# A change to a kernel

A Trainium2 kernel in raw Bass. Each change is traced through the code before it is run; then its result is given, and at the end why.

## The inputs

From the reference program:

~~~python
D_MODEL = 1024
BATCH = 1
SEQ = 2048
DEPTH = 1
GRID_W = 64
CTX_LEN = 256
N_HEADS = 8
N_KV_HEADS = 2
HEAD_DIM = 64
WINDOW = 128
BLOCK = 128
ROPE_BASE = 10000.0
M_HEADS = 4
M_DIM = 128
CHUNK = 128
CONV_W = 3
ATT_WIDTH = N_HEADS * HEAD_DIM
KV_WIDTH = N_KV_HEADS * HEAD_DIM
M_WIDTH = M_HEADS * M_DIM
MIX_WIDTH = ATT_WIDTH + M_WIDTH
IN_SPLITS = (ATT_WIDTH, KV_WIDTH, KV_WIDTH, M_WIDTH, M_WIDTH, M_WIDTH, M_WIDTH, 4 * M_HEADS)
IN_COLS = sum(IN_SPLITS)
N_EXPERTS = 16
EXPERT_FF = 512
CAPACITY = 2
EPS = 1e-6
NEG = -1e30
f32 = jnp.float32
D_MIX = D_MODEL
ATTN_HEADS = 4
QK_NOPE_DIM = 128
QK_ROPE_DIM = 64
QK_HEAD_DIM = QK_NOPE_DIM + QK_ROPE_DIM
V_HEAD_DIM = 128
ATTN_WIDTH = ATTN_HEADS * V_HEAD_DIM
Q_LORA_RANK = 256
KV_LORA_RANK = 128
ROPE_THETA = 10000.0
Q_BLOCK = 128
LRU_WIDTH = D_MIX - ATTN_WIDTH
LRU_HEADS = 4
LRU_BLOCK = LRU_WIDTH // LRU_HEADS
CONV_WIDTH = 4
LRU_C = 8.0
IN_PROJ_WIDTH = Q_LORA_RANK + KV_LORA_RANK + QK_ROPE_DIM + 2 * LRU_WIDTH
def setup_inputs(seed=0):
    out = dict(first_inputs(seed))
    for name, value in second_inputs(seed + 1).items():
        if name != "x":
            out[name + "_2"] = value
    return out
def setup_inputs(seed=0):
    import zlib
    import numpy as np
    out = dict(_drawn_inputs(seed))
    spreads = {}
    factors = {'norm1_w': 5.118,
     'norm2_w': 6.051,
     'q_norm_w': 8.0,
     'k_norm_w': 8.0,
     'sink': 8.0,
     'mlstm_norm_w': 5.51,
     'norm1_g_2': 3.895,
     'q_a_norm_2': 8.0,
     'kv_a_norm_2': 11.626,
     'q_norm_2': 8.0,
     'k_norm_2': 8.0,
     'lru_ba_2': 64.0,
     'lru_bx_2': 48.728,
     'attn_out_norm_2': 31.2,
     'lru_out_norm_2': 28.024,
     'b_router_group_2': 38.792,
     'b_router_expert_2': 45.272,
     'conv_b_2': 8.0,
     'norm2_g_2': 8.0}
    for name, (base, spread) in spreads.items():
        noise = np.random.default_rng([zlib.crc32(name.encode()), seed]).standard_normal(out[name].shape)
        drawn = base * np.exp(spread * noise) if base else spread * noise
        out[name] = __import__('jax').numpy.asarray(drawn.astype(out[name].dtype))
    for name, factor in factors.items():
        out[name] = (out[name] * factor).astype(out[name].dtype)
    return out
~~~

## The kernel

This version passes the check below. Parts that the changes do not touch are left out, as marked.

~~~python
from contextlib import ExitStack
import concourse.bass as bass
import numpy as np
from concourse import mybir
F32 = mybir.dt.float32
BF16 = mybir.dt.bfloat16
I32 = mybir.dt.int32
U32 = mybir.dt.uint32
ALU = mybir.AluOpType
ACT = mybir.ActivationFunctionType
AX = mybir.AxisListType.X
P = 128
D = 1024
# ... lines 14 to 19 left out
BANK = 512
HEADS, KV_HEADS, HEAD = 8, 2, 64
ATT_W, KV_W = HEADS * HEAD, KV_HEADS * HEAD
M_HEADS, M_DIM = 4, 128
# ... lines 24 to 39 left out
    def __init__(self, engine, sem, turn=0, per=0, first=0):
        self.engine, self.sem, self.base, self.n = engine, sem, turn * per + first, 0
# ... lines 42 to 45 left out
class Stage:
# ... lines 47 to 55 left out
    def sb(self, name, shape, dt=F32):
        return self.stack.enter_context(self.nc.sbuf_tensor(f"{self.name}_{name}", shape, dt))
    def ps(self, name, shape, dt=F32):
        return self.stack.enter_context(self.nc.psum_tensor(f"{self.name}_{name}", shape, dt))
    def sem(self, name):
        self.sems.append(self.nc.alloc_semaphore(f"{self.name}_{name}"))
        return self.sems[-1]
# ... lines 63 to 94 left out
class SecondModulation:
    UNITS = Modulation.TURNS * KD
    RING, LENT = 10, 3
    def __init__(self, nc, stack, w_ada):
# ... lines 99 to 101 left out
        self.landed = [nc.alloc_semaphore(f"mod2_landed{j}") for j in range(self.RING)]
# ... lines 103 to 110 left out
    def join(self, s, results, K, vector, b_ada, norms, rows_out, banks):
        self.K, self.vector, self.b_ada, self.norms, self.rows_out, self.banks = K, vector, b_ada, norms, rows_out, banks
        self.cols, *self.scales = results
        self.c = s.sb("mod_c", [P, KD, Modulation.QUAD])
        self.b = s.sb("mod_b", [P, Modulation.TURNS, BANK])
        self.row = s.sb("mod_row", [P, Modulation.TURNS, BANK])
        self.norm_w = s.sb("mod_norm_w", [P, 2, KD])
        names = ("cleared", "small_in", "silued", "made", "added", "turned", "copied", "scaled", "stored")
        (self.cleared, self.small_in, self.silued, self.made, self.added, self.turned, self.copied, self.scaled,
         self.stored) = (s.sem("mod_" + n) for n in names)
        self.SMALL = 16 * (1 + Modulation.ACROSS + 2)
    def clear(self, pool):
        pool.memset(self.c[:, :, :], 0.0).then_inc(self.cleared, 1)
    def load_small(self, sp):
        sp.wait_ge(self.cleared, 1)
        sp.dma_start(self.c[:, :, 0], self.vector, allow_slow_non_contiguous=True).then_inc(self.small_in, 16)
        Q = Modulation.QUAD
# ... lines 128 to 136 left out
    def product(self, pe, n):
        Q = Modulation.QUAD
# ... lines 139 to 157 left out
    def finish(self, dve):
        dve.wait_ge(self.turned, 1)
        A = Modulation.ACROSS
        for g in range(Modulation.TURNS):
            dve.tensor_copy(self.cols[:, g * 16:(g + 1) * 16, 0].rearrange("p (j q) -> p j q", j=A),
                            self.banks[g].rearrange("p (q j r) -> p j q r", q=BANK // P, j=A)[:, :, :, 0]).then_inc(self.copied, 1)
        dve.wait_ge(self.copied, Modulation.TURNS)
        for n in range(2):
            dve.scalar_tensor_tensor(out=self.scales[n][:, :, 0], in0=self.cols[:, 8 + 24 * n:16 + 24 * n, 0], scalar=1.0,
                                     in1=self.norm_w[:, n, :], op0=ALU.add, op1=ALU.mult).then_inc(self.scaled, 1)
        dve.wait_ge(self.scaled, 2)
    def put(self, sp):
        sp.wait_ge(self.added, Modulation.TURNS)
        A, Q = Modulation.ACROSS, Modulation.QUAD
# ... lines 172 to 176 left out
class FirstWeights:
    def __init__(self, nc, stack, w_in, x_rows):
# ... lines 179 to 181 left out
        self.x_landed = [nc.alloc_semaphore(f"inp1_x_landed{j}") for j in range(2)]
# ... lines 183 to 193 left out
def first_modulation(nc, K, results, c, vectors, w_mod, b_mod, norm1, first_weights):
    A, Q = Modulation.ACROSS, Modulation.QUAD
    NV = len(vectors)
    cols, scale1 = results[0], results[1]
    with Stage(nc, "mod1") as s:
# ... lines 199 to 206 left out
        cleared, small_in, silued, made, added, turned, copied, scaled = (s.sem(n) for n in names)
# ... lines 208 to 267 left out
class LateModulation:
    PARTS = 2
    def __init__(self, nc, s, results, c, w_mod, b_mod, norm2, rows_out):
        self.cols, self.scale2, self.c = results[0], results[2], c
# ... lines 272 to 323 left out
    def finish(self, dve):
        dve.wait_ge(self.copied, self.PARTS)
        dve.scalar_tensor_tensor(out=self.scale2[:, :, 0], in0=self.cols[:, 32:40, 0], scalar=1.0, in1=self.norm_w[:, :],
                                 op0=ALU.add, op1=ALU.mult).then_inc(self.scaled, 1)
        dve.wait_ge(self.scaled, 1)
# ... lines 329 to 334 left out
def first_projection(nc, K, groups, first_weights, late_mod, rope, q_norm, k_norm, taps, tm_out, qT_out, kT_out, conv_out, tm_k,
                     gate_rows):
    TB, G, D2 = 2, 256, M_DIM
    w, x, x_landed = first_weights.w, first_weights.x, first_weights.x_landed
    n_cols, fm_lo, tm_chunks = w.shape[2], 768, TM1
    H, W, KEEP = HEADS + KV_HEADS, ATT_W + KV_W, ATT_W + 128
# ... lines 341 to 347 left out
    L = G + 2
# ... lines 349 to 827 left out
class OutWeights:
    def __init__(self, nc, stack, name, w_out, halves, first_place):
        self.nc, self.stack, self.name, self.view = nc, stack, name, w_out.rearrange("(k p) n -> p k n", p=P)
        self.half, self.ahead = [first_place], halves
        self.landed = [nc.alloc_semaphore(f"{name}_landed{h}") for h in range(2)]
        for h in range(1, halves):
            self.add(stack)
    def add(self, stack):
        self.half.append(stack.enter_context(self.nc.sbuf_tensor(f"{self.name}{len(self.half)}", [P, KD // 2, D], F32)))
# ... lines 837 to 846 left out
class OutRows:
    def __init__(self, nc, stack, name, layer, n_logits, rows_in, h_back, mo_rows, turned_in, x_in, norm_w, w_router, gate_row,
                 x_rows=None, gate_landed=None):
        def tile(part, shape):
            return stack.enter_context(nc.sbuf_tensor(f"{name}_{part}", shape, F32))
# ... lines 852 to 860 left out
        self.gr = tile("gr", [P, D]) if x_rows is None else x_rows[:, 1, :]
        self.nw_landed, self.wr_landed = (nc.alloc_semaphore(f"{name}_{part}_landed") for part in ("nw", "wr"))
        self.gr_landed = gate_landed or nc.alloc_semaphore(f"{name}_gr_landed")
        self.mix_landed, self.direct_landed, self.x_landed = (
            [nc.alloc_semaphore(f"{name}_{part}_landed{j}") for j in range(2)] for part in ("mix", "direct", "x"))
# ... lines 866 to 893 left out
class SharedRows:
    def __init__(self, nc):
# ... lines 896 to 899 left out
        self.gate_landed = nc.alloc_semaphore("first_expert_gate_landed")
# ... lines 901 to 911 left out
class ChunkRows:
    def __init__(self, nc, stack, tm_k, tm1):
# ... lines 914 to 917 left out
        self.landed = nc.alloc_semaphore("ml_kv_landed")
# ... lines 919 to 923 left out
def window_attention(nc, K, tm1, qT, kT, sink, att_out, chunk_rows, gate_rows, b_gates, steps, leaving):
# ... lines 925 to 930 left out
    with Stage(nc, "att") as s:
# ... lines 932 to 1104 left out
        def _(dve):
# ... lines 1106 to 1124 left out
            def body(n, j):
# ... lines 1126 to 1137 left out
                dve.wait_ge(summed, n * 2 + 1)
                dve.reciprocal(sums[:, j, :], sums[:, j, :]).then_inc(summed, 1)
                dve.wait_ge(summed, n * 2 + 2)
# ... lines 1141 to 1190 left out
class StepGates:
    PARTS = 3
    def __init__(self, nc, stack):
        n = ROWS // P
        self.cols = stack.enter_context(nc.sbuf_tensor("ml_cols", [P, 5, 2, n, M_HEADS], F32))
        self.rows = stack.enter_context(nc.sbuf_tensor("ml_rows", [self.PARTS * 2 * n, BANK], BF16))
        self.pick = stack.enter_context(nc.sbuf_tensor("ml_pick", [self.PARTS * 2 * n, 2 * n], BF16))
        self.landed = nc.alloc_semaphore("ml_rows_landed")
class GateColumns:
    NC, H = ROWS // P, M_HEADS
    W = NC * H
    def __init__(self, nc, s, K, g, b_gates, banks, steps):
        NC, H, W = self.NC, self.H, self.W
        self.K, self.g, self.b_gates = K, g, b_gates
        self.bg = s.sb("g_bg", [P, 16])
        self.cols, self.steps = steps.cols, steps
# ... lines 1207 to 1222 left out
        self.part = s.sb("g_part", [W, 3, 2, P], BF16)
# ... lines 1224 to 1227 left out
        (self.landed, self.built, self.dch, self.shrunk, self.exped, self.logged, self.forgot, self.summed, self.r_ready,
         self.rowed, self.scanned, self.backed, self.kept, self.turned, self.topped, self.argued, self.all_exped,
         self.mx_ready, self.mx_rowed, self.neg_ready, self.placed, self.parted) = (s.sem("g_" + n) for n in names)
# ... lines 1231 to 1235 left out
    def give_rows(self, sp):
        for k in range(3):
            sp.wait_ge(self.parted, 2 * k + 1)
# ... lines 1239 to 1258 left out
    def part_rows(self, pool):
        neg, rest, part, parted = self.neg, self.rest, self.part, self.parted
        pool.wait_ge(self.neg_ready, 1)
        left = neg[:, :, :]
        for k in range(3):
            pool.tensor_copy(part[:, k, :, :], left).then_inc(parted, 1)
            if k < 2:
                pool.wait_ge(parted, 2 * k + 1)
                pool.tensor_tensor(rest[:, k, :, :], left, part[:, k, :, :], ALU.subtract).then_inc(parted, 1)
                pool.wait_ge(parted, 2 * k + 2)
                left = rest[:, k, :, :]
    def products(self, pe):
        K, W, flat = self.K, self.W, self.flat
        f, turn, pm, dg, back, mx, cols = self.f, self.order, self.pm, self.dg, self.back, self.mx, self.cols
        psB, psR, psP, psM, psN = self.psB, self.psR, self.psP, self.psM, self.psN
        forgot, summed, built, r_ready, rowed, scanned = (self.forgot, self.summed, self.built, self.r_ready, self.rowed,
# ... lines 1275 to 1283 left out
        mm.then_inc(summed, 1)
# ... lines 1285 to 1303 left out
    def exponents(self, act):
        K, W, t, neg, arg, cols, psR = self.K, self.W, self.t, self.neg, self.arg, self.cols, self.psR
# ... lines 1306 to 1318 left out
    def chain(self, dve):
        K, g, NC, H, W, flat = self.K, self.g, self.NC, self.H, self.W, self.flat
        bg, f, t, b, tot, pm, dg, back, top = self.bg, self.f, self.t, self.b, self.tot, self.pm, self.dg, self.back, self.top
        ma, mb, mx, mend, arg, cols = self.ma, self.mb, self.mx, self.mend, self.arg, self.cols
        psB, psR, psP, psM, psN = self.psB, self.psR, self.psP, self.psM, self.psN
        dch, landed, shrunk, logged, forgot, summed = self.dch, self.landed, self.shrunk, self.logged, self.forgot, self.summed
# ... lines 1325 to 1335 left out
        for d in range(2):
            dve.tensor_tensor(t[:, d, :, :], f[:, d, :, :], t[:, d, :, :], ALU.subtract).then_inc(shrunk, 1)
        dve.wait_ge(logged, 1)
        dve.tensor_tensor(f[:, :, :, :], f[:, :, :, :], t[:, :, :, :], ALU.subtract).then_inc(forgot, 1)
        dve.wait_ge(summed, 1)
        dve.tensor_copy(b[:, :, :, :].rearrange("p d n h -> p (d n h)"), psB[:, 0, 0:2 * W])
        ch.done(dve.tensor_copy(tot[:, :, :, :].rearrange("p d n h -> p (d n h)"), psB[:, 1, 0:2 * W]))
        for d in range(2):
            dve.tensor_tensor(cols[:, 0, d, :, :], g[:, :, 8 * d:8 * d + 4], b[:, d, :, :], ALU.subtract).then_inc(r_ready, 1)
# ... lines 1345 to 1378 left out
def mlstm(nc, K, fm, chunk_rows, steps, h_out, out_weights, leaving, load_gate_row):
# ... lines 1380 to 1385 left out
    with Stage(nc, "ml") as s:
# ... lines 1387 to 1406 left out
        cols, rows, pick = steps.cols, steps.rows, steps.pick
# ... lines 1408 to 1422 left out
        def bank(ps, h):
            return ps[:, h // 2, (h % 2) * E1:(h % 2 + 1) * E1]
# ... lines 1425 to 1445 left out
        def _(pool):
# ... lines 1447 to 1468 left out
            for n, to in enumerate((wk_first, wk)):
                weigh_context(pool, 2 * n + 1, to).then_inc(c_weighted_back, 1)
# ... lines 1471 to 1478 left out
        def _(pe):
            pe.wait_ge(chunk_rows.landed, chunk_rows.ALL)
            def grow_context(x):
# ... lines 1482 to 1484 left out
                for h in range(H):
                    pe.matmul(bank(psC, h), wk_first[:, x, h, :], v[:, chunk(x), h, :], start=True, stop=False)
                    mm = pe.matmul(bank(psC, h), wk[:, x, h, :], v[:, chunk(2 + x), h, :], start=False, stop=True)
                mm.then_inc(grown, 1)
            def grow(u):
# ... lines 1490 to 1492 left out
                for h in range(H):
                    mm = pe.matmul(bank(psC, h), wk[:, u % 2, h, :], v[:, c, h, :], start=True, stop=True)
# ... lines 1495 to 1515 left out
            def read_state(u):
# ... lines 1517 to 1520 left out
                for h in range(H):
                    mm = pe.matmul(bank(psQ, h), q[:, chunk(u) - SKIP, h, :], C[:, u % 2, h, :], start=True, stop=True)
                mm.then_inc(read, 1)
            def values(u):
# ... lines 1525 to 1529 left out
                for h in range(H):
                    mm = pe.matmul(bank(psN, h), Wt[:, u % 2, h, :], v[:, c, h, :], start=True, stop=True)
# ... lines 1532 to 1543 left out
        def _(act):
# ... lines 1545 to 1552 left out
            def decay(u):
# ... lines 1554 to 1557 left out
                for h in range(H):
                    ins = act.activation(tmp[:, u % 2, h, :], bank(psQ, h), ACT.Copy, scale=col(1, u)[:, h:h + 1])
# ... lines 1560 to 1576 left out
        def _(dve):
# ... lines 1578 to 1599 left out
            def update(u):
                dve.wait_ge(grown, u - U0 + 3)
                dve.wait_ge(read, u - U0 + 1)
                for h in range(H):
                    ins = dve.scalar_tensor_tensor(out=C[:, u % 2, h, :], in0=C[:, u % 2, h, :], scalar=col(4, u)[:, h:h + 1],
                                                   in1=bank(psC, h), op0=ALU.mult, op1=ALU.add)
                ins.then_inc(updated, 1)
            dve.wait_ge(chunk_rows.landed, chunk_rows.ALL)
            for n, to in enumerate((wk_first, wk)):
                weigh_context(dve, 2 * n, to).then_inc(c_weighted, 1)
# ... lines 1610 to 1625 left out
class RowChoice:
    def __init__(self, nc, s, name, first, last, last_logits, picks):
# ... lines 1628 to 1634 left out
        self.e, self.out_g, self.oh = (s.sb(f"{name}_{part}", [P, T, E]) for part in ("e", "out_g", "oh"))
        self.landed, self.made, self.dch, self.exp_in, self.exped, self.chosen = (
            s.sem(f"{name}_{part}") for part in ("landed", "made", "dch", "exp_in", "exped", "chosen"))
# ... lines 1638 to 1655 left out
    def add_bias(self, dve):
# ... lines 1657 to 1662 left out
        dve.tensor_tensor(self.gp[:, :, :], lg[:, :, 0:G], self.over(gs[:, 0, :], G), ALU.subtract).then_inc(self.exp_in, 1)
        self.count = ch.n
    def choose_group(self, dve):
# ... lines 1666 to 1675 left out
        ch.done(dve.scalar_tensor_tensor(out=e[:, :, :], in0=out_g[:, :, :], scalar=-NEG, in1=self.lg[:, :, G:G + E],
                                         op0=ALU.mult, op1=ALU.add))
        ch.done(dve.tensor_reduce(gs[:, 2, :], e[:, :, :], AX, ALU.max))
        dve.tensor_tensor(e[:, :, :], e[:, :, :], self.over(gs[:, 2, :], E), ALU.subtract).then_inc(self.exp_in, 1)
# ... lines 1680 to 1690 left out
        ch.done(dve.scalar_tensor_tensor(out=e[:, :, :], in0=oh[:, :, :], scalar=-4.0, in1=e[:, :, :], op0=ALU.mult, op1=ALU.add))
# ... lines 1692 to 1697 left out
    def exponent(self, act, n):
        act.wait_ge(self.exp_in, n + 1)
        to = (self.gp, self.e)[n]
        act.activation(to[:, :, :], to[:, :, :], ACT.Exp).then_inc(self.exped, 1)
def out_projection(nc, name, K, layer, rows, make_rows, out_weights, scale2, shift2, n_logits, x_out, xn_out, logits_out, direct_rows,
                   mix_rows, ring=None, picks=None):
    NT = SEQ // P
    PAIRS = NT // 2
    NG = M_HEADS if layer == 1 else 1
# ... lines 1707 to 1713 stand in the diff
    with Stage(nc, name) as s:
        if len(out_weights.half) == 1:
            out_weights.add(s.stack)
        rows = rows or make_rows(s.stack)
        wr, nw, gr, mix, h2, x, mixT = rows.wr, rows.nw, rows.gr, rows.mix, rows.h2, rows.x, rows.mixT
        xo = s.sb("xo", [P, 2, D])
        part = s.sb("part", [P, 4, BANK])
# ... lines 1721 to 1725 left out
        W = rows.column_group
# ... lines 1727 to 1729 left out
        left = s.sb("left", [P, 3, KH, P])
        right = ring.lent() if ring else s.sb("right", [P, 3, KH * BANK])
        t1, t2, t4 = (right[:, n, :].rearrange("p (k n) -> p k n", k=KH) for n in range(3))
        early_choice = RowChoice(nc, s, "early", 0, EARLY_ROWS, logits_out, picks) if picks else None
        psM = s.ps("psM", [P, BANK])
        psO = s.ps("psO", [P, 2, 2, BANK])
        psX = s.ps("psX", [P, 2, BANK])
        psL = s.ps("psL", [P, BANK])
        nw_landed, wr_landed, gr_landed = rows.nw_landed, rows.wr_landed, rows.gr_landed
        mix_landed, direct_landed, x_landed = rows.mix_landed, rows.direct_landed, rows.x_landed
# ... lines 1740 to 1749 stand in the diff
        w_direct, w_normed = out_weights.half[direct // 4], out_weights.half[normed // 4]
        direct_weights_landed, normed_weights_landed = out_weights.landed[direct // 4], out_weights.landed[normed // 4]
        cols = [slice(h * BANK, (h + 1) * BANK) for h in range(2)]
        def slot(t):
            return t % 4
        def direct_of(t):
            return mixT[:, slot(t), direct:direct + KH, :]
        def normed_of(t):
            return mixT[:, slot(t), normed:normed + KH, :]
        def nth(t):
            return 16 * (t // 2 + 1)
        def bank(q, i):
            return psO[:, (made_by(q, i) + 1) % 4 // 2, (made_by(q, i) + 1) % 4 % 2, :]
        @block.sync
        def _(sp):
            def load_direct(t):
                q = t // 2
                if t >= 2:
                    sp.wait_ge(direct_landed[t % 2], nth(t - 2))
# ... lines 1769 to 1775 left out
            def load_x(t):
                if t < 4:
                    sp.wait_ge(taken, 2 * (t - 1))
                else:
                    sp.wait_ge(x_added, t - 3)
# ... lines 1781 to 1801 left out
            if not given:
                sp.wait_ge(direct_scaled, 2)
                sp.wait_ge(normed_scaled, 2)
# ... lines 1805 to 1823 left out
        def _(dve):
            NF = 5 if layer == 1 else 3
            def square_mix(t):
                j = t % 2
                ch = Chain(dve, dch, t, NF)
                hv = mix[:, j, :]
                dve.wait_ge(mix_landed[j], MIX_LOADS * (t // 2 + 1))
                if layer == 1:
                    ch.done(dve.tensor_tensor(hv, hv, h2[:, j, 0, :], ALU.add))
                ch.done(dve.tensor_tensor(sq[:, 0:512], hv, hv, ALU.mult))
                dve.tensor_reduce(st[:, j, 0, 0:NG], sq[:, 0:512].rearrange("p (g d) -> p g d", g=NG), AX, ALU.add
                                  ).then_inc(msq, 1)
            def scale_mix(t):
                j = t % 2
                ch = Chain(dve, dch, t, NF, NF - 3 if layer == 1 else NF - 2)
                hv = mix[:, j, :]
                hg = hv.rearrange("p (g d) -> p g d", g=NG)
                dve.wait_ge(rooted, t + 1)
                ch.done(dve.reciprocal(st[:, j, 2, 0:NG], st[:, j, 1, 0:NG]))
                if layer == 1:
                    dve.wait_ge(gated, t + 1)
                if t == 0:
                    dve.wait_ge(nw_landed, 16)
                ch.done(dve.tensor_tensor(hg, hg, st[:, j, 2, 0:NG].unsqueeze(2).to_broadcast([P, NG, GW]), ALU.mult))
                ins = dve.tensor_tensor(hv, hv, nw[:, :], ALU.mult)
                if layer == 1:
                    ch.done(ins)
                    ins = dve.tensor_tensor(hv, hv, h2[:, j, 1, :], ALU.mult)
                ins.then_inc(mix_ready, 1)
# ... lines 1853 to 1866 stand in the diff
                                         ).then_inc(xsq, 1)
                dve.wait_ge(xrooted, t + 1)
                dve.reciprocal(su[:, j, 2:3], su[:, j, 1:2]).then_inc(inverted, 1)
                dve.wait_ge(inverted, t + 1)
                if t >= 2:
                    dve.wait_ge(xturned, 2 * t - 2)
                dve.tensor_scalar(xn[:, j, :], xo[:, j, :], su[:, j, 2:3], None, ALU.mult).then_inc(xn_ready, 1)
            def first_rest(t):
                dve.wait_ge(made, t + 1)
# ... lines 1876 to 1905 stand in the diff
                n = 4 * (q - 1)
                dve.wait_ge(made, made_by(q, P1))
                if q > 1:
                    dve.wait_ge(summed, 4 * q - 4)
                dve.tensor_copy(part[:, 0, :], bank(q, P1)).then_inc(parted, 1)
                room(a)
                join(q, P2, xo[:, 0, cols[0]], part[:, 0, :], summed, n + 1)
                if more:
                    square_mix(c)
                elif picks:
# ... lines 1916 to 1936 stand in the diff
        @block.scalar
        def _(act):
            def gate(t):
                if layer == 1:
                    j = t % 2
                    act.wait_ge(mix_landed[j], MIX_LOADS * (t // 2 + 1))
                    act.activation(h2[:, j, 1, :], h2[:, j, 1, :], ACT.Sigmoid).then_inc(gated, 1)
            def root_mix(t):
                j = t % 2
                act.wait_ge(msq, t + 1)
                act.activation(st[:, j, 1, 0:NG], st[:, j, 0, 0:NG], ACT.Sqrt, scale=1.0 / GW, bias=K["eps"][:, 0:1]
                               ).then_inc(rooted, 1)
            def keep_mix(t):
                q = t // 2
                if q >= 2:
                    act.wait_ge(made, made_by(q - 2))
                act.wait_ge(turned, t + 1)
                act.activation(normed_of(t), psM[:, :].rearrange("p (k t) -> p k t", k=4), ACT.Copy).then_inc(mixT_ready, 1)
            def root_x(t):
                j = t % 2
                act.wait_ge(xsq, t + 1)
                act.activation(su[:, j, 1:2], su[:, j, 0:1], ACT.Sqrt, bias=K["eps"][:, 0:1]).then_inc(xrooted, 1)
# ... lines 1959 to 1969 left out
                act.activation(lgT[:, :], psL[:, 0:P], ACT.Copy).then_inc(lgT_ready, 1)
            def keep_logits(t):
                act.wait_ge(routed, t + 1)
                to, at = logits_out, t
                if picks:
# ... lines 1975 to 1993 stand in the diff
                keep_turned(a - 2)
                if more:
                    gate(c)
                    gate(d)
                    root_mix(c)
# ... lines 1999 to 2015 stand in the diff
                keep_turned(t)
                keep_across(t)
                keep_logits(t)
        @block.tensor
        def _(pe):
            def first_part(t):
                pe.wait_ge(direct_landed[t], 16)
                for h in range(2):
                    pe.wait_ge(direct_scaled, h + 1)
                    for k in range(KH):
                        pe.matmul(psO[:, t, h, :], direct_of(t)[:, k, :], w_direct[:, k, cols[h]], start=(k == 0), stop=False)
            def first_product(t):
                pe.wait_ge(mixT_ready, t + 1)
                for h in range(2):
                    pe.wait_ge(normed_scaled, h + 1)
                    for k in range(KH):
                        mm = pe.matmul(psO[:, t, h, :], normed_of(t)[:, k, :], w_normed[:, k, cols[h]], start=False, stop=(k == KH - 1))
# ... lines 2033 to 2048 stand in the diff
            def turn(t):
                pe.wait_ge(mix_ready, t + 1)
                if t:
                    pe.wait_ge(mixT_ready, t)
# ... lines 2053 to 2071 left out
                    g = k % ACROSS
                    mm = pe.matmul(psL[g * W:(g + 1) * W, 0:P], wr[:, k, :], h2T[:, k, :], start=(k < ACROSS), stop=(k >= KD - ACROSS),
                                   tile_position=(0, g * W))
                mm.then_inc(routed_across, 1)
            def route(t):
# ... lines 2077 to 2084 stand in the diff
            turn(2)
            turn(3)
            for q in range(1, PAIRS):
                a, b, c, d = (2 * q + n for n in range(4))
                more = q + 1 < PAIRS
                pe.wait_ge(direct_landed[0], nth(a))
                multiply(q, P1, direct_of(a), w_direct[:, :, cols[0]])
# ... lines 2092 to 2115 stand in the diff
                turn_xn(t)
                route_across(t)
                route(t)
        @block.gpsimd
        def _(pool):
            def store(t):
                r = slice(t * P, (t + 1) * P)
                pool.wait_ge(xn_ready, t + 1)
                pool.dma_start(x_out[r, :], xo[:, t % 2, :]).then_inc(x_stored[t % 2], 16)
# ... lines 2125 to 2132 left out
            def make_left(q):
                a, b = 2 * q, 2 * q + 1
                for j in range(2):
                    pool.wait_ge(direct_landed[j], nth(a))
                pool.wait_ge(mixT_ready, b + 1)
                if q > 1:
                    pool.wait_ge(made, made_by(q - 1, P5))
                pool.tensor_tensor(left[:, 0, :, :], direct_of(b), normed_of(b), ALU.add).then_inc(left_made, 1)
                pool.wait_ge(left_made, 4 * q - 3)
                pool.tensor_tensor(left[:, 1, :, :], left[:, 0, :, :], direct_of(a), ALU.subtract).then_inc(left_made, 1)
                pool.wait_ge(left_made, 4 * q - 2)
                if q > 1:
                    pool.wait_ge(made, made_by(q - 1, P3))
                pool.tensor_tensor(left[:, 2, :, :], normed_of(a), left[:, 1, :, :], ALU.subtract).then_inc(left_made, 1)
                pool.tensor_tensor(direct_of(b), direct_of(a), direct_of(b), ALU.subtract).then_inc(left_made, 1)
# ... lines 2148 to 2164 stand in the diff
                if q + 1 < PAIRS:
                    make_left(q + 1)
                if q == PAIRS - 1:
                    pool.drain()
                store(2 * q)
# ... lines 2170 to 2172 left out
def choose_rows(nc, K, lg, rows_out, gates_out, mod, mod_arrays, x_rows, w_gate, shared):
# ... lines 2174 to 2180 left out
    with Stage(nc, "choose") as s:
# ... lines 2182 to 2186 left out
        part = s.sb("part", [P, 3], I32)
# ... lines 2188 to 2196 left out
        more = s.sb("more", [P, 2])
# ... lines 2198 to 2222 left out
        names = ("dch", "begun", "made", "exped", "shares_ready", "gates_stored", "turned", "counted", "summed", "lch", "final_counted",
                 "final_summed", "sel_counted", "base_ready", "placed", "back", "hot_ready", "lane_ready", "tile_ready",
                 "late_tile_ready", "found", "got_ready", "got_turned", "rows_ready", "rows_landed", "grouped")
        (dch, begun, made, exped, shares_ready, gates_stored, turned, counted, summed, lch, final_counted,
# ... lines 2227 to 2229 left out
        mod.join(s, *mod_arrays, [psM[:, g, :] for g in range(Modulation.TURNS)])
# ... lines 2231 to 2301 left out
        def _(pe):
# ... lines 2303 to 2311 left out
            for r in range(ROUNDS):
                pe.wait_ge(counted, 3 * (r + 1))
                pe.matmul(psC[:, 0:3], round_peers[:, :], round_cnt[:, :], start=True, stop=True).then_inc(summed, 1)
# ... lines 2315 to 2351 left out
        def _(dve):
            ch = Chain(dve, dch)
            ch.done(dve.tensor_reduce(red[:, :, 0], lg[:, :, :], AX, ALU.max))
            ch.done(dve.tensor_tensor(lg[:, :, :], lg[:, :, :], red[:, :, 0:1].to_broadcast([P, T, E]), ALU.subtract))
# ... lines 2356 to 2364 left out
            def digit_times(out, bits, add):
                return dve.scalar_tensor_tensor(out=out, in0=more[:, 0:1].to_broadcast([P, add.shape[1]]), scalar=float(1 << bits), in1=add,
                                                op0=ALU.mult, op1=ALU.add)
            for r in range(ROUNDS):
# ... lines 2369 to 2378 left out
                dve.wait_ge(summed, r + 1)
                c.done(dve.tensor_scalar(passing[:, :], psC[:, 0:3], float(CAP), 0.0, ALU.is_ge, ALU.add, accum_out=more[:, 0:1]))
                if r < SPLIT:
                    c.done(digit_times(cand[:, :], bits, base[:, :]))
                elif r == SPLIT:
                    c.done(digit_times(high[:, :], bits, sums[:, 0:1]))
                    c.done(dve.tensor_tensor(cand[:, :], high[:, :].to_broadcast([P, 3]), first_low[:, :], ALU.bitwise_or))
                elif r < ROUNDS - 1:
                    c.done(digit_times(part[:, :], bits, base[:, :]))
                    c.done(dve.tensor_tensor(cand[:, :], high[:, :].to_broadcast([P, 3]), part[:, :], ALU.bitwise_or))
# ... lines 2389 to 2458 left out
def experts(nc, name, K, units, J, FF, x_rows, table, wg, wu, wd, scale2, shift2, n_gates, gate_row, target, block_expert, next_columns,
            shared):
    FB = FF // P
    N = J * P
# ... lines 2463 to 2466 left out
    with Stage(nc, name) as s:
# ... lines 2468 to 2479 left out
        gr = s.sb("gr", [P, D])
# ... lines 2481 to 2511 left out
        def _(sp):
# ... lines 2513 to 2532 left out
            for j in range(WB):
                load(0, j, True)
                if scatter and j == 0:
                    sp.dma_start(gr[:, :], gate_row.to_broadcast([P, D])).then_inc(fixed, 16)
# ... lines 2537 to 2686 left out
def second_projection(nc, K, x_in, scale1, shift1, columns_in, positions, pos_row, inv, q_a_norm, kv_a_norm, w_q_b, w_kv_b, q_norm, k_norm,
# ... lines 2688 to 2693 left out
    L = G + TAPS - 1
# ... lines 2695 to 2706 left out
    with Stage(nc, "inp2") as s:
# ... lines 2708 to 2738 left out
        t4 = s.sb("t4", [P, 4, 2, H, 32])
# ... lines 2740 to 2766 left out
        x_landed = [s.sem(f"x_landed{j}") for j in range(TB)]
# ... lines 2768 to 2823 left out
        def _(dve):
# ... lines 2825 to 2987 left out
            def finish(b):
                dve.wait_ge(norm_rooted, b + 1)
                dve.reciprocal(nrm[:, :], nrm[:, :]).then_inc(fch, 1)
                dve.wait_ge(fch, b + 1)
                for k in range(LB):
                    last_columns.scale(dve, k).then_inc(final, 1)
# ... lines 2994 to 3031 left out
        def _(act):
# ... lines 3033 to 3051 left out
            def bank(name):
                return psX[:, bank_of[name], :]
# ... lines 3054 to 3196 left out
        def _(pe):
# ... lines 3198 to 3211 left out
            def turn_latents(b, j):
                to = free(b, f"L{j}")
# ... lines 3214 to 3217 left out
            def gates(b, k):
                to = free(b, f"G{k}")
# ... lines 3220 to 3223 left out
            def project(b, j):
                pe.wait_ge(slot_kept, b * NS + slot_at[f"L{j}"] + 1)
                for c in range(2):
                    to = free(b, f"Q{j}{c}")
# ... lines 3228 to 3230 left out
                for c in range(2):
                    to = free(b, f"K{j}{c}")
                    pe.matmul(to, lT[:, j, 2, :], wkv[:, c * BANK:(c + 1) * BANK], start=True, stop=True).then_inc(slotted, 1)
            def turn_heads(b, j):
                pe.wait_ge(rotated, b * TB + (j + 1))
                for c in range(3):
                    to = free(b, f"T{j}{c}")
# ... lines 3238 to 3244 left out
            def sum_squares(b):
                to = free(b, "N")
# ... lines 3247 to 3301 left out
            to = free(last, "N")
# ... lines 3303 to 3359 left out
class FirstHead:
    def __init__(self, nc, columns, T_in, v_in, first):
# ... lines 3362 to 3365 left out
        self.landed, self.v_landed = nc.alloc_semaphore("head0_landed"), nc.alloc_semaphore("head0_v_landed")
# ... lines 3367 to 3380 left out
def latent_attention(nc, K, T_in, v_in, out, first_head, out_weights, out_rows, leaving, last_columns, lru_out):
# ... lines 3382 to 3384 left out
    N = H * NT
# ... lines 3386 to 3759 left out
class Ring:
    def __init__(self, nc, stack, w_up, w_down):
# ... lines 3762 to 3764 left out
        self.landed = [nc.alloc_semaphore(f"moe2_landed{j}") for j in range(SLOTS2)]
# ... lines 3766 to 3770 left out
def routed_experts(nc, K, x_rows, row_table, row_from, unit_experts, done_by, ring, scale2, shift2, gate_row, out, shared):
    name, FF, FB, NU, WB, XB, UNROLL = "moe2", FF2, FF2 // P, UNITS2, SLOTS2, 2, 4
    LANES = range(LOTS)
    with Stage(nc, name) as s:
# ... lines 3775 to 3787 left out
        gr = s.sb("gr", [P, D])
# ... lines 3789 to 4014 left out
def hybrid_blocks(nc, A, out):
# ... lines 4016 to 4043 left out
    with ExitStack() as outer:
# ... lines 4045 to 4047 left out
        gate_landed = nc.alloc_semaphore("out1_gr_landed")
# ... lines 4049 to 4109 left out
    still = np.concatenate([np.ones((CTX, 2 * n_freq)), np.zeros((CTX, 2 * n_freq))], 1)
# ... lines 4111 to 4155 left out
~~~

## The check

Each version is built for the chip and then run in the instruction-level simulator with its race detector on. The run must end, and the outputs must be finite and agree with the reference within bounds. A version can fail by a data race, a semaphore race, a deadlock, NaN or inf, wrong values, a read of memory that it has not written, or a refusal by the build. The simulator fills memory that was never written with NaN and refuses most reads of bytes that still belong to an earlier tile.

## Change 1, to the kernel above

~~~diff
--- before.py
+++ after.py
@@ -1707,7 +1707,7 @@
     GW = 512 // NG
     KH = KD // 2
     given = rows is not None
-    P1, P2, P6, P7, P5, P3, P4 = range(7)
+    P1, P2, P6, P5, P3, P7, P4 = range(7)
     NPR = 7
     def made_by(q, i=P4):
         return 2 + NPR * (q - 1) + i + 1 if q else 2
@@ -1740,10 +1740,10 @@
         x_stored = [s.sem(f"x_stored{j}") for j in range(2)]
         names = ("dch", "inverted", "msq", "rooted", "gated", "mix_ready", "turned", "mixT_ready", "made", "taken", "xsq",
                  "xrooted", "xn_ready", "xturned", "h2T_ready", "folding", "routed_across", "lgT_ready", "routed", "lg_ready",
-                 "direct_scaled", "normed_scaled", "right_dve", "right_pool", "left_made", "parted", "summed", "x_added")
+                 "direct_scaled", "normed_scaled", "right_made", "left_made", "parted", "summed", "x_added")
         (dch, inverted, msq, rooted, gated, mix_ready, turned, mixT_ready, made, taken, xsq,
          xrooted, xn_ready, xturned, h2T_ready, folding, routed_across, lgT_ready, routed, lg_ready,
-         direct_scaled, normed_scaled, right_dve, right_pool, left_made, parted, summed, x_added) = (s.sem(n) for n in names)
+         direct_scaled, normed_scaled, right_made, left_made, parted, summed, x_added) = (s.sem(n) for n in names)
         block = s.block()
         MIX_LOADS = (3 if layer == 1 else 1) * 16
         direct, normed = rows.direct, 4 - rows.direct
@@ -1853,14 +1853,16 @@
             def room(t):
                 if t >= 2:
                     dve.wait_ge(x_stored[t % 2], 32 * (t // 2))
+            def add_x(t):
+                j = t % 2
+                dve.wait_ge(summed, 4 * (t // 2) - 2 + 2 * j)
+                dve.wait_ge(x_landed[j], nth(t))
+                dve.tensor_tensor(xo[:, j, :], xo[:, j, :], x[:, j, :], ALU.add).then_inc(x_added, 1)
             def finish(t):
                 j = t % 2
                 if t < 2:
                     dve.wait_ge(taken, 2 * t + 2)
                 else:
-                    dve.wait_ge(summed, 4 * (t // 2) - 1 + j)
-                    dve.wait_ge(x_landed[j], nth(t))
-                    dve.tensor_tensor(xo[:, j, :], xo[:, j, :], x[:, j, :], ALU.add).then_inc(x_added, 1)
                     dve.wait_ge(x_added, t - 1)
                 dve.tensor_tensor_reduce(out=sq[:, :], in0=xo[:, j, :], in1=xo[:, j, :], scale=1.0 / D,
                                          scalar=0.0, op0=ALU.mult, op1=ALU.add, accum_out=su[:, j, 0:1]
@@ -1876,30 +1878,48 @@
                 dve.wait_ge(x_landed[t], 16)
                 for h in range(2):
                     dve.tensor_tensor(xo[:, t, cols[h]], psO[:, t, h, :], x[:, t, cols[h]], ALU.add).then_inc(taken, 1)
-                finish(t)
+            def scale_weights(w, scaled):
+                for h in range(2):
+                    dve.tensor_tensor(w[:, :, cols[h]], w[:, :, cols[h]], gr[:, cols[h]].unsqueeze(1).to_broadcast([P, KH, BANK]),
+                                      ALU.mult).then_inc(scaled, 1)
+            def make_right(n):
+                if n == 1:
+                    dve.wait_ge(direct_scaled, 2)
+                    ins = dve.tensor_tensor(t1, w_direct[:, :, cols[1]], w_direct[:, :, cols[0]], ALU.subtract)
+                elif n == 2:
+                    dve.wait_ge(normed_scaled, 2)
+                    dve.wait_ge(right_made, 1)
+                    ins = dve.tensor_tensor(t2, w_normed[:, :, cols[1]], t1, ALU.subtract)
+                elif n == 3:
+                    dve.wait_ge(made, 2)
+                    ins = dve.tensor_tensor(w_direct[:, :, cols[1]], w_normed[:, :, cols[1]], w_direct[:, :, cols[1]], ALU.subtract)
+                else:
+                    dve.wait_ge(right_made, 2)
+                    ins = dve.tensor_tensor(t4, w_normed[:, :, cols[0]], t2, ALU.subtract)
+                ins.then_inc(right_made, 1)
             def join(q, i, to, other, done, n):
                 dve.wait_ge(made, made_by(q, i))
                 dve.wait_ge(parted, n)
-                return dve.tensor_tensor(to, bank(q, i), other, ALU.add).then_inc(done, 1)
+                dve.tensor_tensor(to, bank(q, i), other, ALU.add).then_inc(done, 1)
             dve.wait_ge(gr_landed, 16)
             dve.wait_ge(direct_weights_landed, 32)
-            for h in range(2):
-                dve.tensor_tensor(w_direct[:, :, cols[h]], w_direct[:, :, cols[h]], gr[:, cols[h]].unsqueeze(1).to_broadcast([P, KH, BANK]),
-                                  ALU.mult).then_inc(direct_scaled, 1)
-            for t in range(2):
-                square_mix(t)
-                scale_mix(t)
-            dve.wait_ge(direct_scaled, 2)
-            dve.tensor_tensor(t1, w_direct[:, :, cols[1]], w_direct[:, :, cols[0]], ALU.subtract).then_inc(right_dve, 1)
+            scale_weights(w_direct, direct_scaled)
+            square_mix(0)
+            scale_mix(0)
+            square_mix(1)
+            dve.wait_ge(normed_weights_landed, 32)
+            scale_weights(w_normed, normed_scaled)
+            scale_mix(1)
+            make_right(1)
             square_mix(2)
             scale_mix(2)
-            dve.wait_ge(normed_scaled, 2)
-            dve.wait_ge(right_dve, 1)
-            dve.tensor_tensor(t2, w_normed[:, :, cols[1]], t1, ALU.subtract).then_inc(right_dve, 1)
+            make_right(2)
             square_mix(3)
             scale_mix(3)
-            for t in range(2):
-                first_rest(t)
+            first_rest(0)
+            first_rest(1)
+            finish(0)
+            finish(1)
             for q in range(1, PAIRS):
                 a, b, c, d = (2 * q + n for n in range(4))
                 more = q + 1 < PAIRS
@@ -1916,21 +1936,26 @@
                     dve.wait_ge(lg_ready, EARLY_ROWS)
                     early_choice.add_bias(dve)
                 join(q, P6, part[:, 1, :], part[:, 0, :], parted, n + 1)
+                if q == 1:
+                    make_right(3)
                 if more:
                     scale_mix(c)
-                join(q, P7, part[:, 2, :], part[:, 1, :], parted, n + 2)
-                if more:
                     square_mix(d)
                 elif picks:
                     early_choice.choose_group(dve)
                 join(q, P5, part[:, 3, :], part[:, 1, :], parted, n + 2)
-                room(b)
-                join(q, P5, xo[:, 1, cols[1]], part[:, 2, :], summed, n + 3)
+                if q == 1:
+                    make_right(4)
                 if more:
                     scale_mix(d)
-                join(q, P3, xo[:, 0, cols[1]], part[:, 3, :], summed, n + 4)
+                join(q, P3, xo[:, 0, cols[1]], part[:, 3, :], summed, n + 3)
+                add_x(a)
                 finish(a)
+                room(b)
+                join(q, P7, xo[:, 1, cols[1]], part[:, 3, :], summed, n + 3)
+                join(q, P7, part[:, 2, :], part[:, 1, :], parted, n + 2)
                 join(q, P4, xo[:, 1, cols[0]], part[:, 2, :], summed, n + 4)
+                add_x(b)
                 finish(b)
             if picks:
                 early_choice.choose_experts(dve)
@@ -1975,19 +2000,19 @@
                     to, at = (early_choice.lg, t) if t < EARLY_ROWS else (logits_out, t - EARLY_ROWS)
                 act.activation(to[:, at, :], psL[:, 2 * P:2 * P + n_logits], ACT.Copy).then_inc(lg_ready, 1)
             gate(0)
+            root_mix(0)
             gate(1)
-            root_mix(0)
             keep_mix(0)
             root_mix(1)
             keep_mix(1)
             gate(2)
+            root_mix(2)
             gate(3)
-            root_mix(2)
+            keep_mix(2)
             root_mix(3)
+            keep_mix(3)
             root_x(0)
-            keep_mix(2)
             root_x(1)
-            keep_mix(3)
             for q in range(1, PAIRS):
                 a, b, c, d = (2 * q + n for n in range(4))
                 more = q + 1 < PAIRS
@@ -1999,17 +2024,18 @@
                 elif picks:
                     early_choice.exponent(act, 0)
                 keep_across(a - 2)
+                if more:
+                    root_mix(d)
                 keep_turned(b - 2)
                 keep_logits(a - 2)
                 if more:
-                    root_mix(d)
                     keep_mix(c)
                 elif picks:
                     early_choice.exponent(act, 1)
+                root_x(a)
                 keep_across(b - 2)
                 if more:
                     keep_mix(d)
-                root_x(a)
                 keep_logits(b - 2)
                 root_x(b)
             for t in range(NT - 2, NT):
@@ -2033,16 +2059,12 @@
                 mm.then_inc(made, 1)
             def multiply(q, i, lhs, rhs):
                 n = 4 * (q - 1)
-                if q == 1 and i <= P7:
+                if q == 1 and i <= P5:
                     pe.wait_ge(taken, i + 1)
-                elif i == P1:
-                    pe.wait_ge(parted, n - 1)
-                elif i in (P2, P6, P7):
-                    pe.wait_ge(summed, n - 3 + i)
-                elif i == P3:
-                    pe.wait_ge(summed, n + 1)
-                else:
-                    pe.wait_ge(parted, n + 1 if i == P5 else n + 2)
+                elif i in (P1, P6, P3, P4):
+                    pe.wait_ge(parted, n + {P1: -1, P6: 0, P3: 1, P4: 2}[i])
+                if q > 1 and i in (P2, P6, P5) or i == P7:
+                    pe.wait_ge(summed, n + {P2: -2, P6: -1, P5: 0, P7: 1}[i])
                 for k in range(KH):
                     mm = pe.matmul(bank(q, i), lhs[:, k, :], rhs[:, k, :], start=(k == 0), stop=(k == KH - 1))
                 mm.then_inc(made, 1)
@@ -2077,8 +2099,8 @@
                 pe.wait_ge(lgT_ready, t + 1)
                 pe.matmul(psL[:, 2 * P:2 * P + n_logits], lgT[:, :], fold[:, :], start=True, stop=True).then_inc(routed, 1)
             first_part(0)
+            first_part(1)
             turn(0)
-            first_part(1)
             turn(1)
             first_product(0)
             first_product(1)
@@ -2092,24 +2114,27 @@
                 turn_xn(a - 2)
                 pe.wait_ge(mixT_ready, a + 1)
                 multiply(q, P2, normed_of(a), w_normed[:, :, cols[0]])
+                if q == 1:
+                    pe.wait_ge(right_made, 2)
                 pe.wait_ge(left_made, 4 * q - 2)
-                if q == 1:
-                    pe.wait_ge(right_dve, 2)
                 multiply(q, P6, left[:, 1, :, :], t2)
                 route_across(a - 2)
-                pe.wait_ge(left_made, 4 * q)
-                if q == 1:
-                    pe.wait_ge(right_pool, 2)
-                multiply(q, P7, direct_of(b), w_direct[:, :, cols[1]])
+                multiply(q, P5, left[:, 0, :, :], t1)
                 turn_xn(b - 2)
                 route(a - 2)
-                multiply(q, P5, left[:, 0, :, :], t1)
+                pe.wait_ge(left_made, 4 * q - 1)
+                multiply(q, P3, left[:, 2, :, :], w_normed[:, :, cols[1]])
                 if more:
                     turn(c)
-                multiply(q, P3, left[:, 2, :, :], w_normed[:, :, cols[1]])
+                if q == 1:
+                    pe.wait_ge(right_made, 3)
+                pe.wait_ge(left_made, 4 * q)
+                multiply(q, P7, direct_of(b), w_direct[:, :, cols[1]])
                 route_across(b - 2)
                 if more:
                     turn(d)
+                if q == 1:
+                    pe.wait_ge(right_made, 4)
                 multiply(q, P4, normed_of(b), t4)
                 route(b - 2)
             for t in range(NT - 2, NT):
@@ -2148,17 +2173,7 @@
             if early_choice:
                 early_choice.build(pool)
             build_fold()
-            pool.wait_ge(gr_landed, 16)
-            pool.wait_ge(normed_weights_landed, 32)
-            for h in range(2):
-                pool.tensor_tensor(w_normed[:, :, cols[h]], w_normed[:, :, cols[h]], gr[:, cols[h]].unsqueeze(1).to_broadcast([P, KH, BANK]),
-                                   ALU.mult).then_inc(normed_scaled, 1)
-            pool.wait_ge(normed_scaled, 2)
-            pool.wait_ge(right_dve, 2)
-            pool.tensor_tensor(t4, w_normed[:, :, cols[0]], t2, ALU.subtract).then_inc(right_pool, 1)
             make_left(1)
-            pool.wait_ge(made, 2)
-            pool.tensor_tensor(w_direct[:, :, cols[1]], w_normed[:, :, cols[1]], w_direct[:, :, cols[1]], ALU.subtract).then_inc(right_pool, 1)
             store(0)
             for q in range(1, PAIRS):
                 store(2 * q - 1)
~~~

### Trace

1. The diff, in order.
 - Product order becomes P1=0, P2=1, P6=2, P5=3, P3=4, P7=5, P4=6. This shifts `made_by` and `bank`, hence the psO banks.
 - `right_dve` and `right_pool` merge into `right_made`.
 - `add_x` is split from `finish` (summed, x_landed, xo, x).
 - `first_rest` loses its `finish`. New `scale_weights` and `make_right` cover w_direct, w_normed, gr, t1, t2, t4.
 - The DVE prologue is reordered. In the DVE loop P7 moves after finish(a), C22 is formed from part 3, and the summed numbers change.
 - ACT: root_mix, keep_mix and root_x are reordered.
 - PE: the bank waits in `multiply`, the prologue and the loop order change.
 - Pool: weight scaling, t4 and the w_direct update are removed.

2. Banks. `bank` takes (made_by+1)%4.
 - q=1 gives P1..P4 in order: 0,1,2,3,0,1,2.
 - q=2: 3,0,1,2,3,0,1.
 - q=7 (P1 is product 42+2+1=45): 2,3,0,1,2,3,0.
 Every product therefore reuses the bank of the product four before it. `first_part` filled banks 0..3 as (t,h), and `taken` counts them 1..4. At q=1, P1,P2,P6,P5 wait for taken 1,2,3,4, which matches bank for bank.

3. Counts per pair, n=4(q-1). The DVE emits:
 - parted: copy n+1, P6 n+2, P5 n+3, P7 into part 2 n+4.
 - summed: P2 n+1, P3 n+2, P7 into xo n+3, P4 n+4.
 Does each PE reuse wait cover the last reader?
 - P1 follows the old P5: its read is parted n-1, waited.
 - P2 follows the old P3: summed n-2, waited.
 - P6 follows the old P7, which has two readers, summed n-1 and parted n. `i in (P1, P6, P3, P4)` gives parted n+0 and the second `if` gives summed n-1. Both are present.
 - P5 follows P4: summed n.
 - P3 follows this pair's P1: parted n+1.
 - P7 follows P2: summed n+1, also at q=1 through `or i == P7`.
 - P4 follows P6: parted n+2.
 At q=2, n=4, these are 3, 2, (4 and 3), 4, 5, 5, 6. No bank is overwritten early.

4. Does the algebra still hold? part 1 = P1+P6. part 3 = P1+P6+P5. xo[0,cols1] = part 3+P3. The new xo[1,cols1] = P7+part 3 = P1+P6+P7+P5, the same sum that part 2 + P5 used to give. part 2 = P7+part 1, and xo[1,cols0] = part 2+P4 with t4 = w_normed0 - t2. Operands on the PE: P6 left 1 by t2, P5 left 0 by t1, P3 left 2 by w_normed cols1, P7 the difference a-b by the rewritten w_direct cols1. Values agree.

5. Same-engine reads on the DVE. The Trainium skill (VectorE page) says program order does not make a read after write safe. The joins wait: P2 parted n+1, P6 n+1, P5 n+2, P3 n+3, P7 into xo n+3 (part 3), P7 into part 2 n+2 (part 1), P4 n+4. Each equals the count of its operand's writer. `add_x(a)` waits summed 4q-2 = n+2, covering P2 and P3; `add_x(b)` waits 4q = n+4. For t=2,3 that is 2 and 4. `finish` then waits x_added t-1: 1 and 2. Rewriting part 0 at q>1 waits summed 4q-4, which also follows the last part 3 reader. `room(b)` precedes both writes of xo slot 1 and finish(b)'s xn write.

6. Weights. Who orders gr for the w_normed scaling, now that Pool's `wait_ge(gr_landed, 16)` is gone? The DVE waits `gr_landed, 16` before the first scaling, and `normed_weights_landed, 32` before the second. make_right(1) waits direct_scaled 2. make_right(2) waits normed_scaled 2 and right_made 1. make_right(3) overwrites w_direct cols1; its older readers are first_part, covered by made 2, and make_right(1), covered by right_made 1 waited earlier. make_right(4) waits right_made 2. One engine emits 1,2,3,4 in that order. PE waits 2 before P6 and P5, 3 before P7, 4 before P4. All writers are ordered.

7. Left operands. P6 waits left_made 4q-2, covering left 0 for P5. P3 waits 4q-1, P7 waits 4q. Pool rewrites left 0 after made_by(q-1,P5); is old left 1, read by P6, free then? P6 is product 2, P5 product 3, and the TensorE page states matmuls complete in program order, so yes. left 2 waits for P3. Pool's removed waits concerned only weights, which make_left never touches.

8. Chain counts on dch: layer 1 uses 2 in square and 3 in scale; the other uses 1 and 2. Calls still run square t, scale t, square t+1 in order: 0,0,1,1,2,2,3,3, then c,c,d,d. The base t*NF holds. The shared `sq`: each scale_mix waits `rooted`, hence the reduce, before the next square or finish rewrites `sq`.

9. Prologue, deadlock question. scale_mix(1) needs rooted 2; ACT reaches root_mix(1) after keep_mix(0), which needs turn(0), which needs mix_ready 1 after scale_mix(0). PE's first_part(1) before it needs only direct_scaled 2 and direct_landed. scale_mix(2) needs keep_mix(1), hence turn(1), available. scale_mix(3) needs keep_mix(2), hence turn(2), after the first products, whose normed_scaled 2 and mixT_ready 2 are already due. first_rest and finish then run, and root_x(0), root_x(1) follow keep_mix(3). SP's wait on normed_scaled 2 now needs square_mix(1), so mix tile 1 must have been loaded before it; those load lines are left out.

10. Loop, middle trip. ACT root_mix(d) needs square_mix(d), which follows P6's join and scale_mix(c), whose root came earlier. keep_mix(c) needs turn(c), after P3; PE's route(a-2) before that needs keep_across(a-2), already passed. The moved root_x(a) blocks ACT until finish(a): that needs P3, scale_mix(d), room(a) and xturned 2a-2, none of which needs keep_across(b-2) or keep_mix(d). Then P7, route_across(b-2), turn(d), P4 proceed. room(a) needs store(2q-2), behind make_left(q), whose mixT_ready 2q+2 came from the previous trip. SP's load_x(c) needs add_x(a), which followed scale_mix(d) before as well.

11. Last trip q=7: choose_group needs exponent 0, which ACT issues after keep_turned(12); exponent 1 waits exp_in 2. Neither needs the moved root_x(14). The epilogue is unchanged. No SBUF or PSUM allocation grows, and one semaphore fewer is taken.

12. Weighing. The riskiest new access is P6 overwriting the bank of the previous pair's P7, now read twice; it is closed by parted n together with summed n-1. No fault is certain or possible on the printed lines. What remains open is SP's omitted load order around normed_scaled. The forecast is that the version passes.

Verdict before the run: it passes the check (chance of passing: 88 in 100).

### Result

The version passed the check.

## Why change 1 passed

A near version deadlocked:

~~~text
DeadlockException: Deadlock detected!
simulate(): machine quiescent with 7 timeline(s) still parked — deadlock:
  Core 0: ACT waits for DVE, DVE waits for ACT.
  The program has branches, so an instruction said to be still to come may never run.
  Core 0: ACT is stuck at I-8874 (Activation, kernel.py:1973): out1_msq (Sem139) is 5 and must be >= 6. DVE I-8356 (TensorReduce, kernel.py:1834) would add 1, but comes 5 instructions after I-8347, where DVE is stuck; 10 more instructions would add to it.
[cut]
~~~

From that version to this one:

~~~diff
--- before.py
+++ after.py
@@ -1941,19 +1941,18 @@
                 if more:
                     scale_mix(c)
+                    square_mix(d)
+                elif picks:
+                    early_choice.choose_group(dve)
                 join(q, P5, part[:, 3, :], part[:, 1, :], parted, n + 2)
                 if q == 1:
                     make_right(4)
+                if more:
+                    scale_mix(d)
                 join(q, P3, xo[:, 0, cols[1]], part[:, 3, :], summed, n + 3)
                 add_x(a)
                 finish(a)
-                if more:
-                    square_mix(d)
-                elif picks:
-                    early_choice.choose_group(dve)
                 room(b)
                 join(q, P7, xo[:, 1, cols[1]], part[:, 3, :], summed, n + 3)
                 join(q, P7, part[:, 2, :], part[:, 1, :], parted, n + 2)
-                if more:
-                    scale_mix(d)
                 join(q, P4, xo[:, 1, cols[0]], part[:, 2, :], summed, n + 4)
                 add_x(b)
@@ -2026,15 +2025,16 @@
                     early_choice.exponent(act, 0)
                 keep_across(a - 2)
+                if more:
+                    root_mix(d)
                 keep_turned(b - 2)
                 keep_logits(a - 2)
                 if more:
-                    root_mix(d)
                     keep_mix(c)
                 elif picks:
                     early_choice.exponent(act, 1)
+                root_x(a)
                 keep_across(b - 2)
                 if more:
                     keep_mix(d)
-                root_x(a)
                 keep_logits(b - 2)
                 root_x(b)
~~~

The order of DVE and ACT around `finish(a)` is where this could most easily have broken. `finish(a)` holds the DVE at `dve.wait_ge(xrooted, t + 1)` until ACT runs `root_x(a)`. ACT issues `root_mix(d)` before that, and it waits `act.wait_ge(msq, t + 1)`, an increment that only `square_mix(d)` makes.

In the near version `square_mix(d)` stood after `finish(a)`, so each engine waited for the other. The message fits q = 1: d = 5, `out1_msq` is 5 and must be >= 6, and the missing TensorReduce lies 5 instructions beyond the stuck DVE instruction. That this instruction is the `xrooted` wait of `finish(2)`, value 3, is likely; the text naming it is cut.

The passing version issues `square_mix(d)` before `finish(a)`. A second ring stood behind the first: `root_x(a)` followed `keep_mix(d)`, which needs `turn(d)`, hence `scale_mix(d)`, then also after `finish(a)`. `scale_mix(d)` now precedes `finish(a)`, and `root_x(a)` precedes `keep_mix(d)`; either move breaks that ring. Moving only the ACT lines would leave the first ring closed (not run).

The deciding rule comes from the code and the message: a wait cannot be met by an instruction queued behind something that needs that wait's engine to go on. The Trainium skill's PSUM page gives ScalarE and VectorE queues as strict FIFO.

On a chip. No chip run of this version is shown, and a pass in the simulator leaves that open.

The trace in hindsight. The forecast was right. Step 10 decided it: it placed `square_mix(d)` after P6's join, let `root_mix(d)` pass, and found that `finish(a)` needs nothing behind `root_x(a)` on ACT. Recounted, the banks, the `parted` and `summed` values, the chain counts and `right_made` all agree with the code. Step 9 left one doubt, the SP load order around `normed_scaled`, whose lines are left out; the pass settles it for the simulator.

To carry over. When one engine's work is reordered in a software-pipelined loop, list each round trip to another engine and check that everything queued there ahead of the answer is fed by work issued before the asking engine blocks. Here that means `square_mix(d)` before `finish(a)`, because `root_mix(d)` precedes `root_x(a)`.
